# A change to a kernel

A Trainium2 kernel in raw Bass. Each change is traced through the code before it is run; then its result is given, and at the end why.

## The inputs

From the reference program:

~~~python
D_MODEL = 2048
BATCH = 1
SEQ = 256
DEPTH = 1
DEC_BATCH = 8
DEC_SEQ = 1
PAST_LEN = 2048
PAGE_SIZE = 128
F32 = jnp.float32
HEAD_DIM = 128
RET_HEADS = D_MODEL // (2 * HEAD_DIM)
NSA_HEADS = D_MODEL // (2 * HEAD_DIM)
NSA_KV_HEADS = 2
RET_W = RET_HEADS * HEAD_DIM
NSA_W = NSA_HEADS * HEAD_DIM
KV_W = NSA_KV_HEADS * HEAD_DIM
MIX_W = RET_W + NSA_W
RET_CHUNK = 128
RET_ROPE_THETA = 10000.0
ROPE_THETA = 500000.0
ROT_DIM = HEAD_DIM // 4
CMP_BLOCK = 64
SEL_TOPK = 16
WINDOW = 512
WIN_Q_BLOCK = 128
SEL_Q_BLOCK = 64
N_GROUPS = 4
EXPERTS_PER_GROUP = 8
N_EXPERTS = N_GROUPS * EXPERTS_PER_GROUP
EXPERT_TOPK = 2
D_EXPERT = 512
MOE_BLOCK = 128
LN_EPS = 1e-5
GN_EPS = 1e-5
NEG = -1e30
DEEPNORM_ALPHA = (2 * DEPTH) ** 0.25
DEEPNORM_BETA = (8 * DEPTH) ** -0.25
SPLITS = (RET_W, RET_W, RET_W, RET_W, NSA_W, KV_W, KV_W, KV_W, KV_W, KV_W, KV_W, NSA_HEADS * 3)
IN_W = sum(SPLITS)
kernel_name = 'retnet_nsa_hymba_hmoe_deepnorm_step'
~~~

The reference program's inputs, by name, type and shape:

~~~text
x_prompt: float32 [1, 256, 2048]
x_sample: float32 [8, 1, 2048]
cache_cmp_k: float32 [1, 160, 128, 2, 128]
cache_cmp_v: float32 [1, 160, 128, 2, 128]
cache_sel_k: float32 [1, 160, 128, 2, 128]
cache_sel_v: float32 [1, 160, 128, 2, 128]
cache_win_k: float32 [1, 8, 512, 2, 128]
cache_win_v: float32 [1, 8, 512, 2, 128]
state_ret: float32 [1, 8, 8, 128, 128]
page_table: int32 [8, 16]
w_in: float32 [1, 2048, 6680]
w_cmp_k: float32 [1, 64, 128]
w_cmp_v: float32 [1, 64, 128]
ret_gn_g: float32 [1, 1024]
w_o: float32 [1, 2048, 2048]
ln1_g: float32 [1, 2048]
ln1_b: float32 [1, 2048]
w_group: float32 [1, 2048, 4]
b_group: float32 [1, 4]
w_expert: float32 [1, 2048, 32]
b_expert: float32 [1, 32]
w_gate: float32 [1, 32, 2048, 512]
w_up: float32 [1, 32, 2048, 512]
w_down: float32 [1, 32, 512, 2048]
ln2_g: float32 [1, 2048]
ln2_b: float32 [1, 2048]
~~~

## The kernel

This version passes the check below. Parts that the changes do not touch are left out, as marked.

~~~python
from contextlib import ExitStack
import numpy as np
import concourse.bass as bass
from concourse import mybir
F32 = mybir.dt.float32
I32 = mybir.dt.int32
ALU = mybir.AluOpType
F32R = mybir.dt.float32r
ACT = mybir.ActivationFunctionType
AX_X = mybir.AxisListType.X
P = 128
D = 2048
KT = D // P
NP_TOK, NS_TOK = 256, 8
T = NP_TOK + NS_TOK
TOK = ((0, 128), (128, 128), (256, 8))
DH = 128
H = 8
KV = 2
# ... lines 20 to 24 left out
CHUNK = 512
# ... lines 26 to 31 left out
BS = 32
# ... lines 33 to 35 left out
NB = NE + N_WIDE
POSITION = tuple(e for e in range(NE) for _ in range(1 + (e in WIDE_AT)))
FIRST_BLOCK = tuple(POSITION.index(e) for e in range(NE))
BY_RANK = WIDE_AT + tuple(e for e in range(N_FIRST, NE) if e not in WIDE_AT) + tuple(range(N_FIRST))
STEPS = tuple((r, FIRST_BLOCK[BY_RANK[r]] - FIRST_BLOCK[BY_RANK[r - 1]] - 1) for r in range(1, NE)
# ... lines 41 to 46 stand in the diff
ALPHA = 2.0 ** 0.25
NEG = -1e30
EPS = 1e-5
RET_SCALE = DH ** -0.5
# ... lines 51 to 54 left out
def _layout(parts):
    at, places = 0, {}
    for name, a in parts:
        places[name] = (at, a.shape[1])
        at += a.shape[1]
    table = np.zeros((P, at), np.float32)
# ... lines 61 to 63 left out
def constants():
# ... lines 65 to 77 left out
    prompt = [
        ("ident", np.eye(P)), ("dmask", dmask), ("causal", causal),
# ... lines 80 to 85 left out
        ("eps", np.full((P, 1), EPS)),
# ... lines 87 to 89 left out
    router = [
        ("ident", np.eye(P)), ("eps", np.full((P, 1), EPS)),
# ... lines 92 to 141 left out
        self.base, self.at, self.end = base, first, end
# ... lines 143 to 154 left out
T_WIDE = 2 * P + BS
# ... lines 156 to 165 left out
N_TILES = 2 * len(GROUP_COLS)
Q_TILE, R_TILE = 12, 20
FRONT_SLOTS = 3
G_Q, G_RQ, G_RK, G_KV5, G_KVW, G_RV, G_RG = range(7)
N_WIN = 6
# ... lines 171 to 173 left out
N_UNITS, N_FRONT_UNITS = 32, 9
def phase_f(nc, a, o, m, sem):
    arena, ps, ft, cst = m.arena, m.ps, m.xt, m.cst
    _, CP = constants()[0]
    c_ = lambda n, r=P: cst[0:r, CP[n][0]:CP[n][0] + CP[n][1]]
    ident = c_("ident")
# ... lines 180 to 205 left out
    s_t, rows = m.s_t, m.rows
# ... lines 207 to 212 left out
    S = {n: sem(n) for n in names.split()}
# ... lines 214 to 224 left out
    with nc.Block() as block:
# ... lines 226 to 242 left out
        def _(pool):
# ... lines 244 to 251 left out
            for u in range(N_UNITS):
# ... lines 253 to 265 left out
                at = (g * 4 + rows8 // 2) * 2 + rows8 % 2
# ... lines 267 to 280 left out
        def _(act):
# ... lines 282 to 286 left out
            def tok_out(p):
                act.wait_ge(S["k_tok"], p + 1)
                A.copy(tok[:, p], ps[:, 2 + p % 2, :].rearrange("p (t c) -> p t c", t=2)).then_inc(S["tok_in"], 1)
# ... lines 290 to 293 left out
            def take_tile(n):
                act.wait_ge(S["tile_done"], n + 1)
                bank = ps[:, n % 2, 0:T]
                if n < 4:
                    A.copy(kt[:, n // 2, n % 2], bank).then_inc(S["a_free"], 1)
                elif n < 6:
                    A.copy(ck_t[:, n % 2], bank).then_inc(S["a_free"], 1)
                elif n < Q_TILE:
# ... lines 302 to 304 left out
                    A.copy(v_t[:, n % 2], bank[:, 0:NP_TOK]).then_inc(S["a_free"], 1)
                elif n < R_TILE:
# ... lines 307 to 309 left out
                    A.copy(q_t[:, i % 3], bank).then_inc(S["a_free"], 1)
                else:
                    r, j = (n - R_TILE) // 8, (n - R_TILE) % 8
                    h = 2 * r + j % 2
                    if j in (4, 5):
# ... lines 315 to 317 left out
                        A.copy(rv_t[:, j % 2], bank[:, 0:NP_TOK]).then_inc(S["a_free"], 1)
                    elif j in (6, 7):
# ... lines 320 to 322 left out
                        A.activation(rg_t[:, j % 2], bank[:, 0:NP_TOK], ACT.Silu).then_inc(S["a_free"], 1)
# ... lines 324 to 338 left out
            for n in range(N_TILES + 3):
                if n == 2:
                    act.wait_ge(S["gl_in"], 16)
                    act.wait_ge(S["zero_ready"], 2)
                    A.copy(w_gl[:, :, 0:NGL], gl_packed.rearrange("p (k n) -> p k n", k=KT)).then_inc(S["gl_wide"], 1)
# ... lines 344 to 355 left out
                if n == 10:
                    act.wait_ge(S["c4_ready"], 1)
                    A.copy(kc4, ps[:, 4, 0:8].rearrange("p (k b) -> p k b", k=KV))
                    A.copy(vc4[0:4, :], ps[0:4, 4, 256:512]).then_inc(S["c4_in"], 1)
                if n == 12:
                    act.wait_ge(S["gl_done"], 1)
                    A.copy(gl_sb, ps[:, 4, 0:T]).then_inc(S["gl_ev"], 1)
# ... lines 363 to 372 left out
                if Q_TILE + 3 <= n < R_TILE + 3:
                    act.wait_ge(S["n_pt"], n - Q_TILE - 2)
                    A.copy(prob_t[:, 0:512], ps[:, 4, :]).then_inc(S["a_pt"], 1)
# ... lines 376 to 381 left out
                if Q_TILE + 3 <= n < R_TILE + 3:
                    i = n - Q_TILE - 3
                    act.wait_ge(S["n_o"], i + 1)
                    A.copy(ft[:, H + i, 0:NP_TOK], ps[:, 7, 0:NP_TOK]).then_inc(S["n_out"], 1)
                if n >= R_TILE + 6:
                    r, j = (n - R_TILE) // 8, (n - R_TILE) % 8
                    if j in (6, 7):
                        h = 2 * r + j - 6
                        act.wait_ge(S["r_var"], h + 1)
                        A.activation(rstd[:, h % 2], agg[:, h % 2, :, 1], ACT.Sqrt, bias=c_("eps")).then_inc(S["r_std"], 1)
            act.wait_ge(S["s_rows"], 1)
            A.copy(rows[0:64, 0:3, :], ps[0:64, 2, 0:384].rearrange("p (g d) -> p g d", g=3))
            A.copy(rows[0:32, 3, :], ps[0:32, 2, 384:512]).then_inc(S["s_rows_in"], 1)
            act.wait_ge(S["s_rows_in"], 1)
            act.dma_start(m.ps_v.rearrange("s (h d) -> (s h) d", d=DH), rows[0:64, 0, :]).then_inc(S["s_kept"], 16)
            act.dma_start(m.kv5_d.rearrange("s x d -> (s x) d"), rows[0:64, 2, :]).then_inc(S["s_kept"], 16)
            act.dma_start(m.kvw_d.rearrange("s x d -> (s x) d"), rows[0:32, 3, :]).then_inc(S["s_kept"], 16)
# ... lines 399 to 407 left out
        def _(v):
# ... lines 409 to 418 left out
            def rope_full(n):
# ... lines 420 to 424 left out
                bank = ps[:, n % 2, 0:T]
# ... lines 426 to 445 left out
            def shares(i):
# ... lines 447 to 468 left out
            def normed(h):
                u = h % 2
                v.wait_ge(S["r_o"], h + 1)
                bank = ps[:, 4 + u]
# ... lines 473 to 487 left out
            def pool_unit(u):
# ... lines 489 to 492 left out
                rows = gath[:, g]
# ... lines 494 to 512 left out
            for n in range(N_TILES + 3):
# ... lines 514 to 539 left out
                late = n >= R_TILE + 5
# ... lines 541 to 558 left out
                units = 1 if 3 <= n < 3 + N_FRONT_UNITS or R_TILE < n < N_TILES and j not in (5, 6) else 0
# ... lines 560 to 564 left out
        def _(pe):
# ... lines 566 to 579 left out
            def to_rows(n, src):
# ... lines 581 to 583 left out
                for t in (0, 1):
                    at = t * 256 + kv * P
# ... lines 586 to 694 left out
            for n in range(N_TILES + 3):
                last_tile = n >= N_TILES
                r, j = (n - R_TILE) // 8, (n - R_TILE) % 8
                late = n >= R_TILE + 5
# ... lines 699 to 741 left out
            pe.transpose(ps[0:32, 2, 3 * P:4 * P], s_t[:, G_KVW, 0:32], ident).then_inc(S["s_rows"], 1)
# ... lines 743 to 750 left out
def phase_s(nc, a, o, m, sem):
    arena, ps, xt, ident, tr = m.arena, m.ps, m.xt, m.cst[:, 0:P], m.s_t
# ... lines 753 to 785 left out
    S = {n: sem(n) for n in names.split()}
# ... lines 787 to 789 left out
    with nc.Block() as block:
# ... lines 791 to 837 left out
        def _(act):
# ... lines 839 to 847 left out
            A.copy(kct.rearrange("p a b -> p (a b)"), ps[:, 1, :]).then_inc(S["s_kct_in"], 1)
# ... lines 849 to 852 left out
            def turned_probs(h):
                act.wait_ge(S["s_pt"], h + 1)
                A.copy(pt[:, h], ps[:, h, :].rearrange("p (j r) -> p j r", j=4)).then_inc(S["s_pt_a"], 1)
            def keep_out(q):
                act.wait_ge(S["s_vst"], 2 * q + 2)
                A.copy(outs[:, 2 * q:2 * q + 2, :], ps[:, 4 + q, :].rearrange("p (b d) -> p b d", b=2)).then_inc(S["s_out_a"], 1)
            for i in range(2 * NS_TOK):
                if i >= 2:
                    act.wait_ge(S["s_scored"], i - 1)
                for c in range(5):
                    n = 5 * i + c
                    act.wait_ge(S["s_turned"], n + 1)
                    A.copy(keys_t[:, i % 2, c], ps[:, 5 + n % 3, :]).then_inc(S["s_keys"], 1)
# ... lines 866 to 875 left out
            A.activation(std[0:64, :], agg[0:64, 1:2], ACT.Sqrt, bias=m.cst[0:64, CP["eps"][0]:CP["eps"][0] + 1]).then_inc(S["s_std"], 1)
            turned_probs(1)
            act.wait_ge(S["s_ft"], 1)
            A.copy(xt[:, 0:H, NP_TOK:T], ps[:, 2, 256:320].rearrange("p (s h) -> p h s", h=H)).then_inc(S["s_ftin"], 1)
            keep_out(2)
            act.wait_ge(S["s_ot"], 1)
            A.copy(xt[:, H:2 * H, NP_TOK:T], ps[:, 0, 0:64].rearrange("p (s h) -> p h s", h=H)).then_inc(S["s_fin"], 1)
# ... lines 883 to 885 left out
        def _(v):
# ... lines 887 to 911 left out
            def shares(h):
# ... lines 913 to 1002 left out
        def _(pe):
            id64 = ident[0:64, 0:64]
            def turns(i):
                b, kv = i // 2, i % 2
                for c in range(5):
# ... lines 1008 to 1014 left out
                    for j in range(4):
                        rows = pages[b % 4][:, 4 * c + j, :] if c < 4 else windows[:, b % N_WIN, j * KV * DH:(j + 1) * KV * DH]
                        last = pe.transpose(ps[:, 5 + n % 3, j * P:(j + 1) * P], rows[:, kv * DH:(kv + 1) * DH], ident)
                    last.then_inc(S["s_turned"], 1)
            def scores(i):
                b, kv = i // 2, i % 2
                h = b // 4
                first, final = b % 4 == 0 and kv == 0, b % 4 == 3 and kv == 1
# ... lines 1023 to 1035 left out
            def turn_peaks(h):
# ... lines 1037 to 1039 left out
                pe.transpose(ps[0:2, 3, 0:P], mx[:, h, :], ident).then_inc(S["s_mxt"], 1)
            def turn_back(h):
# ... lines 1042 to 1044 left out
                pe.transpose(ps[:, 3, 404:406], m_row[0:2, :], ident[0:2, 0:2]).then_inc(S["s_back"], 1)
# ... lines 1046 to 1076 left out
            def fold(q):
                pe.wait_ge(S["s_out_v" if q % 2 else "s_out_a"], q // 2 + 1)
                for b in (2 * q, 2 * q + 1):
                    for kv in range(KV):
                        at = 8 * b + 4 * kv
# ... lines 1082 to 1088 left out
            for i in range(2 * NS_TOK + 1):
                if i < 2 * NS_TOK:
                    turns(i)
                if i == 1:
# ... lines 1093 to 1098 left out
                    for h in (0, 1):
                        for br, new in ((0, [sk[:, 4 + kv, 4 * h:4 * h + 4] for kv in range(KV)]), (1, [wk[:, kv, 4 * h:4 * h + 4] for kv in range(KV)])):
                            at = 256 + 8 * h + 4 * br
                            for kv in range(KV):
                                last = pe.matmul(ps[0:32, 3, at:at + 4], q_kv[:, kv, 32 * h:32 * h + 32], new[kv], start=(kv == 0), stop=(kv == 1))
# ... lines 1104 to 1130 left out
            pe.transpose(ps[0:64, 2, 0:DH], ot_r, ident).then_inc(S["s_or"], 1)
# ... lines 1132 to 1149 left out
def phase_m(nc, a, o, m, sem):
    arena, ps, xt = m.arena, m.ps, m.xt
    _, _, (cr, CR) = constants()
    r_ = lambda n, r=P: m.cr[0:r, CR[n][0]:CR[n][0] + CR[n][1]]
    ident = r_("ident")
# ... lines 1155 to 1157 left out
    sums_y = view(arena, LN0, 2, D)
    w_r = view(arena, WR0, KT, NG + NE)
    n_lg = NG + NE
    lasting = Taker(arena, XT0 - 68, XT0)
    agg, rstd, shift, gb_x = lasting(3, 2), lasting(3), lasting(3), lasting(2, KT)
# ... lines 1163 to 1169 stand in the diff
    gb_r, cols = sm(2, KT), sm(2)
    spread, lg_t = top(2, n_lg), top(T)
    gb_in, diag = sm(P), sm(2, n_lg)
    bias, lg = sm(n_lg), sm(3, n_lg)
# ... lines 1174 to 1187 left out
    pick, pick_w, pick_1 = big(3, P), big(3, P), big(3, P)
    ye = big(D)
    versus, stepped = view(ye, 0, NE, NE), view(ye, 0, len(STEPS), NE)
    ge, listed = view(ye, 0, NOVER, NE), view(ye, NOVER * NE, NE - N_FIRST, NE)
    at_block, in_block, prod = view(ye, 1536, 3, NE), view(ye, 1632, 3, NE), view(ye, 1728, 2, 3, NE)
    sel_t = m.sel_t
# ... lines 1194 to 1200 stand in the diff
    wg = a["w_gate"].rearrange("e (p k) f -> e p k f", p=P)
    wu = a["w_up"].rearrange("e (p k) f -> e p k f", p=P)
    wd = a["w_down"].rearrange("e (u p j) f -> e u p j f", p=P, j=2)
# ... lines 1204 to 1220 left out
    last_use = {PLACE[c % NSLOT]: c for c in range(n_static)}
    by_use = sorted(range(NSLOT), key=lambda s: last_use[s])
    own, spare = by_use[0:5], by_use[5:]
# ... lines 1224 to 1230 stand in the diff
        free = (S["used"], last_use[s] + 1) if c < len(spare) else (S["o_used"], c - len(spare) + 1)
        return s, 16 * fills, free
    position = POSITION
    ends_position = [b + 1 == NB or position[b + 1] != position[b] for b in range(NB)]
    held = [b for b in range(NB) if not ends_position[b]]
    n_units = 9
    final = NB - 1
    assert NB % 4 == 2 and ends_position[final] and ends_position[final - 1]
# ... lines 1239 to 1242 left out
    def down_done(b):
        if b in held:
            return S["d_dn"], held.index(b) + 1
        return S["used"], n_wo + 12 * position[b] + 12
    h_by_k = [h[0:n, t].rearrange("p (k q) -> p k q", k=KT) for t, (_, n) in enumerate(TOK)]
    in_order = lambda t, n: h[0:n, t].rearrange("p (k q) -> p q k", k=KT)
    with nc.Block() as block:
# ... lines 1250 to 1253 left out
        def _(sp):
# ... lines 1255 to 1270 left out
            for e in range(NE):
# ... lines 1272 to 1276 left out
                for i in range(6):
# ... lines 1278 to 1282 left out
                    elif in_two(6 * e + i):
# ... lines 1284 to 1303 left out
            for half in (0, 1):
                sp.wait_ge(S["f_o"], half + 1)
                cols = slice(half * D // 2, (half + 1) * D // 2)
                sp.dma_start(o["y_p"][0, 0:P, cols], sums_y[:, 0, cols]).then_inc(S["f_st"], 16)
# ... lines 1308 to 1313 left out
        def _(pool):
            pool.wait_ge(S["d_ln_free"], 1)
            for j, name in enumerate(("ln1_g", "ln1_b")):
                for c in range(4):
                    pool.dma_start(ln_rows[BS * c:BS * c + 1, j, :], a[name][:, c * CHUNK:(c + 1) * CHUNK]).then_inc(S["d_ln"], 16)
# ... lines 1319 to 1324 left out
        def _(act):
# ... lines 1326 to 1336 left out
            for n in range(KT):
                act.wait_ge(S["c_tr"], n + 1)
                eight = slice(n * P // KT, (n + 1) * P // KT)
                for t in (0, 1):
                    A.copy(in_order(t, P)[:, eight, :], ps[:, 2 + n % 2, t * P:(t + 1) * P].rearrange("p (q k) -> p q k", k=KT))
                A.copy(in_order(2, NS_TOK)[:, eight, :], ps[0:NS_TOK, 2 + n % 2, 2 * P:3 * P].rearrange("p (q k) -> p q k", k=KT)).then_inc(S["c_rows_in"], 1)
            act.wait_ge(S["c_lt"], 1)
            A.copy(lg_t[0:n_lg, :], ps[0:n_lg, 4, 0:T]).then_inc(S["c_lt_in"], 1)
            act.wait_ge(S["c_mv"], 1)
            A.activation(rstd, agg[:, :, 1], ACT.Sqrt, bias=r_("eps")).then_inc(S["c_std"], 1)
# ... lines 1347 to 1351 left out
            for t, (t0, n) in enumerate(TOK):
                A.activation(h[0:n, t], h[0:n, t], ACT.Identity, bias=shift[0:n, t:t + 1], scale=rstd[0:n, t:t + 1]).then_inc(S["c_h"], 1)
            def gathered(b):
                act.wait_ge(S["d_gath"], b + 1)
                A.copy(xg.rearrange("p k q -> p (k q)"), ps[:, 2, :]).then_inc(S["d_xg"], 1)
# ... lines 1357 to 1359 left out
            def hidden_turned(b):
                act.wait_ge(S["d_ht"], b + 1)
                A.copy(hs.rearrange("p c u s -> p (c u s)"), ps[:, 1, 0:4 * BS]).then_inc(S["d_hs"], 1)
            def gates_turned(n, first, rows):
                act.wait_ge(S["d_turn"], n + 1)
                A.copy(sel_t[first:first + rows, 0:T], ps[0:rows, 5, 0:T]).then_inc(S["d_turned"], 1)
            def outputs(b, first):
                act.wait_ge(*down_done(b))
                for n in range(4):
                    last = A.copy(ye[first:first + BS, n * CHUNK:(n + 1) * CHUNK], ps[BS * n:BS * n + BS, 4, :])
                last.then_inc(S["d_ye"], 1)
            def over(i):
                with act.If(n_over > i):
                    act.wait_ge(S["o_gath"], i + 1)
                    A.copy(xg.rearrange("p k q -> p (k q)"), ps[:, 2, :]).then_inc(S["o_xg"], 1)
                    act.wait_ge(S["o_turn"], i + 1)
                    A.copy(sel_t[64:96, 0:T], ps[0:BS, 5, 0:T]).then_inc(S["o_turned"], 1)
                    act.wait_ge(S["o_used"], 12 * i + 8)
                    A.activation(hb[64:P, :], ps[0:64, 0, 0:2 * P], ACT.Silu).then_inc(S["o_sil"], 1)
                    act.wait_ge(S["o_ht"], i + 1)
                    A.copy(hs.rearrange("p c u s -> p (c u s)"), ps[:, 1, 0:4 * BS]).then_inc(S["o_hs"], 1)
                    act.wait_ge(S["o_used"], 12 * i + 12)
                    for n in range(4):
                        last = A.copy(ye[64:96, n * CHUNK:(n + 1) * CHUNK], ps[BS * n:BS * n + BS, 4, :])
                    last.then_inc(S["o_ye"], 1)
                    if i + 1 < NOVER:
                        over(i + 1)
            gathered(0)
            for b in range(NB):
                if b == HOIST:
# ... lines 1390 to 1397 stand in the diff
                hidden_turned(b)
                if b % 4 == 1 and b < final:
# ... lines 1400 to 1414 stand in the diff
                A.activation(shares[:, t, 0:4], total[:, t, :], ACT.Copy, scale=-1.0 / D, accum_out=less[:, t:t + 1]).then_inc(S["f_less"], 1)
            def deviation(t):
                act.wait_ge(S["f_less"], t + 1)
                A.activation(squares, sums_y[:, t], ACT.Square, bias=less[:, t:t + 1], accum_out=spread_of[:, t:t + 1]).then_inc(S["f_sq"], 1)
                act.wait_ge(S["f_sq"], t + 1)
                A.activation(rstd[:, t:t + 1], spread_of[:, t:t + 1], ACT.Sqrt, scale=1.0 / D, bias=r_("eps")).then_inc(S["f_std"], 1)
# ... lines 1421 to 1428 left out
            A.activation(s_rstd, ps[:, 1, 1:2], ACT.Sqrt, bias=r_("eps")).then_inc(S["f_sstd"], 1)
            deviation(1)
            for half in (0, 1):
                act.wait_ge(S["f_o"], half + 3)
                cols = slice(half * D // 2, (half + 1) * D // 2)
                act.dma_start(o["y_p"][0, P:2 * P, cols], sums_y[:, 1, cols]).then_inc(S["f_st"], 16)
        @block.vector
        def _(v):
            done = m.dve
            done.link(v.memset(agg, 1.0))
            done.link(v.memset(sel_t[:, T:T_WIDE], 0.0))
# ... lines 1440 to 1447 left out
            for j in (0, 1):
                last = v.tensor_scalar(diag[0:n_lg, j], ident[0:n_lg, 0:n_lg], cols[0:n_lg, j:j + 1], None, ALU.mult)
# ... lines 1450 to 1453 left out
            def row_stats(n):
                v.wait_ge(S["c_rows_in"], n + 1)
                for t, (_, rows) in enumerate(TOK):
                    last = v.bn_stats(stats[0:rows, t, n, :], in_order(t, rows)[:, n * P // KT:(n + 1) * P // KT, :])
# ... lines 1458 to 1467 left out
            for t, (_, n) in enumerate(TOK):
# ... lines 1469 to 1535 left out
            def select(of, first, at, n, over=None):
# ... lines 1537 to 1543 left out
                link(v.tensor_scalar(code_g, of, float(first), None, ALU.subtract), "o_code")
                for t, (_, rows) in enumerate(TOK):
                    iota = r_("slots", rows)[:, 0:n]
                    c0, c1 = code_g[0:rows, 0, t:t + 1], code_g[0:rows, 1, t:t + 1]
                    v.tensor_scalar(pick[0:rows, t, cols], iota, c0, None, ALU.is_equal)
                    v.tensor_scalar(pick_w[0:rows, t, cols], iota, c0, gate_w[0:rows, 0, t:t + 1], ALU.is_equal, ALU.mult)
                    last = v.tensor_scalar(pick_1[0:rows, t, cols], iota, c1, gate_w[0:rows, 1, t:t + 1], ALU.is_equal, ALU.mult)
                link(last, "o_eq")
                for t, (_, rows) in enumerate(TOK):
                    iota = r_("slots", rows)[:, 0:n]
                    c1 = code_g[0:rows, 1, t:t + 1]
                    v.scalar_tensor_tensor(pick[0:rows, t, cols], iota, c1, pick[0:rows, t, cols], ALU.is_equal, ALU.add)
                    last = v.tensor_tensor(pick_w[0:rows, t, cols], pick_w[0:rows, t, cols], pick_1[0:rows, t, cols], ALU.add)
                last.then_inc(S["d_sel" if over is None else "o_sel"], 1)
# ... lines 1558 to 1565 left out
            done.link(v.tensor_tensor(keys, counts, r_("counts"), ALU.mult))
            done.link(v.tensor_tensor(keys, keys, r_("key"), ALU.add))
# ... lines 1568 to 1599 left out
            def add_unit(u):
                if u < 8:
                    out = sums_y[:, u // 4, u % 4 * CHUNK:(u % 4 + 1) * CHUNK]
                else:
                    out = acc_s
                return v.tensor_tensor(out, out, ps[:, 5 + u % 3, :], ALU.add)
            def add_outputs(n):
# ... lines 1607 to 1612 stand in the diff
                for t, (_, n) in enumerate(TOK):
                    R = slice(0, n) if t < 2 else slice(BS * c, BS * c + n)
                    out = sums_y[R, t, chunk] if t < 2 else acc_s[R]
                    some = in_order(t, n)[:, c * CHUNK // KT:(c + 1) * CHUNK // KT, :]
# ... lines 1617 to 1622 left out
            done.link(v.tensor_tensor(listed[0:1], first_row(place), r_("starts", 1).unsqueeze(2).broadcast_to([1, NE - N_FIRST, NE]), ALU.is_equal))
            done.link(v.tensor_tensor(listed[0:1], listed[0:1], first_row(r_("experts")), ALU.mult))
# ... lines 1625 to 1645 left out
            done.link(v.tensor_tensor(ge[0:1], endb[0:1].unsqueeze(1).broadcast_to([1, NOVER, NE]),
                                      r_("over", 1).unsqueeze(2).broadcast_to([1, NOVER, NE]), ALU.is_le))
            done.link(v.tensor_reduce(over_f[0:1, 0:NOVER], ge[0:1], AX_X, ALU.add))
            done.link(v.tensor_scalar(over_f[0:1, 0:NOVER], over_f[0:1, 0:NOVER], float(NE - 1), None, ALU.min))
# ... lines 1650 to 1656 stand in the diff
            def over(i):
                with v.If(n_over > i):
                    if i:
                        v.wait_ge(S["o_turn"], i)
                        v.wait_ge(S["o_gath"], i)
                    select(ov_code, BS * i, 64, BS, i)
                    v.wait_ge(S["o_xt"], i + 1)
                    v.tensor_tensor(xs_4, turned_rows, per_row[0], ALU.mult).then_inc(S["o_xm"], 1)
                    v.wait_ge(S["o_xm"], i + 1)
                    v.tensor_tensor(xs_4, xs_4, per_row[1], ALU.add).then_inc(S["o_xs"], 1)
                    v.wait_ge(S["o_sil"], i + 1)
                    v.tensor_tensor(hb[64:P, :], hb[64:P, :], ps[64:P, 0, 0:2 * P], ALU.mult).then_inc(S["o_hb"], 1)
                    for u in range(n_units):
                        v.wait_ge(S["o_comb"], n_units * i + u + 1)
                        add_unit(u).then_inc(S["o_add"], 1)
                    if i + 1 < NOVER:
                        over(i + 1)
            for b in range(NB):
                if 1 <= b < 5:
                    residual(b - 1)
# ... lines 1677 to 1683 stand in the diff
                if b + 1 < NB:
                    turned(b + 1)
                if b % 4 == 2 and b // 4 + 1 < N_GROUP:
                    v.wait_ge(S["d_turn"], b // 4 + 1)
                    select(code, P * (b // 4 + 1), 0, P)
            over(0)
            def less_mean(t):
# ... lines 1691 to 1695 left out
                v.scalar_tensor_tensor(centred, sums_y[:, t], less[:, t:t + 1], ln2[0], ALU.add, ALU.mult).then_inc(S["f_sub"], 1)
            def normed(t):
# ... lines 1698 to 1701 left out
                for half in (0, 1):
                    cols = slice(half * D // 2, (half + 1) * D // 2)
                    v.scalar_tensor_tensor(sums_y[:, t, cols], centred[:, cols], rstd[:, t:t + 1], ln2[1][:, cols], ALU.mult, ALU.add).then_inc(S["f_o"], 1)
            v.wait_ge(S["f_comb"], 1)
# ... lines 1706 to 1712 stand in the diff
            less_mean(0)
            normed(0)
            less_mean(1)
# ... lines 1716 to 1718 left out
            done.link(v.scalar_tensor_tensor(acc_s, acc_s, s_nmean, ln_rows[:, 0, :], ALU.add, ALU.mult))
            v.scalar_tensor_tensor(acc_s, acc_s, s_rstd, ln_rows[:, 1, :], ALU.mult, ALU.add).then_inc(S["f_so"], 1)
            normed(1)
        @block.tensor
        def _(pe):
            def spare_products(count):
                for _ in range(count):
                    pe.matmul(ps[:, 7, :], ident, m.cr[:, 0:CHUNK], start=True, stop=True)
            def affine_turned():
                pe.wait_ge(S["c_in"], 112)
                pe.transpose(ps[:, 5, 0:2 * KT], gb_in[0:2 * KT, :], ident[0:2 * KT, 0:2 * KT]).then_inc(S["c_gbt"], 1)
# ... lines 1730 to 1734 left out
            def scale_column():
                pe.wait_ge(S["c_gw"], 1)
                for k in range(KT):
                    last = pe.matmul(ps[0:n_lg, 5, 64:65], w_r[:, k, :], r_("ones")[:, 0:1], start=(k == 0), stop=(k == KT - 1))
                last.then_inc(S["c_cols"], 1)
            def spread_columns():
                pe.wait_ge(S["c_diag"], 1)
                for j in (0, 1):
                    last = pe.matmul(ps[:, 5, 128 + j * n_lg:128 + (j + 1) * n_lg], r_("ones", n_lg), diag[0:n_lg, j], start=True, stop=True)
                last.then_inc(S["c_spread"], 1)
            def from_tile(n):
# ... lines 1746 to 1748 left out
                for t, (t0, rows) in enumerate(TOK):
                    last = pe.transpose(ps[0:rows, 2 + n % 2, t * P:(t + 1) * P], ht[:, n, t0:t0 + rows], ident)
# ... lines 1751 to 1774 left out
            for t, (t0, n) in enumerate(TOK):
                last = pe.matmul(ps[0:n, 5, t * n_lg:(t + 1) * n_lg], lg_t[0:n_lg, t0:t0 + n], ident[0:n_lg, 0:n_lg], start=True, stop=True)
# ... lines 1777 to 1779 left out
            for t in range(3):
                pe.matmul(ps[:, 5, 32 * t:32 * t + 32], r_("before"), both[:, t], start=True, stop=(t == 0))
                if t:
                    pe.matmul(ps[:, 5, 32 * t:32 * t + 32], r_("ones"), both[:, 0] if t == 1 else sums[:, 0], start=False, stop=True)
            pe.matmul(ps[:, 6, 32:64], r_("ones"), sums[:, 1], start=True, stop=True).then_inc(S["c_cum"], 1)
            spare_products(5)
            def gather(at):
                for t, (_, n) in enumerate(TOK):
                    for q in range(4):
                        last = pe.matmul(ps[BS * q:BS * q + BS, 2, :].rearrange("p (a c) -> p a c", a=4), pick[0:n, t, at:at + BS],
                                         h_by_k[t][:, 4 * q:4 * q + 4, :], start=(t == 0), stop=(t == 2))
                return last
            def turn():
                for q in range(4):
                    last = pe.transpose(ps[:, 3, q * P:(q + 1) * P], xg[:, q, :], ident)
                return last
            def turn_gates(at, width):
# ... lines 1797 to 1806 stand in the diff
                    if i and between:
                        between(i)
                    first = 4 * (i // 2) + i % 2
                    for full_sem, filled in landed[i]:
                        pe.wait_ge(full_sem, filled)
                    for kk in range(4):
                        k = 4 * i + kk
                        for q in range(4):
                            s, at = slots[first + 2 * (q // 2)], kk * CHUNK + q % 2 * (CHUNK // 2)
                            last = pe.matmul(ps[BS * q:BS * q + BS, 0, 0:CHUNK // 2], xs[:, kk * 4 + i, :], ring[:, s, at:at + CHUNK // 2],
# ... lines 1817 to 1822 left out
            def turn_hidden():
                for c in (0, 1):
                    last = pe.transpose(ps[:, 1, 2 * c * BS:(2 * c + 2) * BS], hb.rearrange("p (n c) -> p c n", c=2)[64:P, c, :], ident[64:P, 64:P])
                return last
            def down(slots, landed, release, freed):
                for f in range(4):
                    for full_sem, filled in landed[f]:
                        pe.wait_ge(full_sem, filled)
                    for n in range(4):
                        last = pe.matmul(ps[BS * n:BS * n + BS, 4, :], hs[:, f % 2, f // 2, :], ring[:, slots[f], n * CHUNK:(n + 1) * CHUNK],
# ... lines 1833 to 1836 left out
            def unit(u, rows, bank):
                if u < 8:
                    t0, n = TOK[u // 4]
                    return pe.matmul(ps[:, bank, :], sel_t[rows, t0:t0 + n], ye[rows, u % 4 * CHUNK:(u % 4 + 1) * CHUNK], start=True, stop=True)
                for c in range(4):
# ... lines 1842 to 1853 stand in the diff
            def spread(c):
                pe.wait_ge(S["d_ln"], 128)
                if c:
                    pe.wait_ge(S["d_ln_free"], c + 1)
                row = slice(BS * c, BS * c + 1)
# ... lines 1859 to 1864 stand in the diff
                        pe.wait_ge(S["f_y"], 1)
                    slots = [over_slot(12 * i + j)[0] for j in range(12)]
                    landed = [(full[s], over_slot(12 * i + j)[1]) for j, s in enumerate(slots)]
                    pe.wait_ge(S["o_sel"], i + 1)
                    gather(64).then_inc(S["o_gath"], 1)
                    if i:
                        pe.wait_ge(S["o_turned"], i)
                        pe.wait_ge(S["o_add"], n_units * i)
                    turn_gates(64, BS).then_inc(S["o_turn"], 1)
                    pe.wait_ge(S["o_xg"], i + 1)
                    turn().then_inc(S["o_xt"], 1)
                    pe.wait_ge(S["o_xs"], i + 1)
                    hidden(slots[0:8], [landed[0:4:2], landed[1:4:2], landed[4:8:2], landed[5:8:2]], True, S["o_used"])
                    pe.wait_ge(S["o_hb"], i + 1)
                    turn_hidden().then_inc(S["o_ht"], 1)
                    pe.wait_ge(S["o_hs"], i + 1)
                    down(slots[8:12], [landed[8 + f:9 + f] for f in range(4)], True, S["o_used"])
                    pe.wait_ge(S["o_ye"], i + 1)
                    pe.wait_ge(S["o_turned"], i + 1)
                    for u in range(n_units):
                        if n_units * i + u >= 3:
                            pe.wait_ge(S["o_add"], n_units * i + u - 2)
                        unit(u, slice(64, 96), 5 + u % 3).then_inc(S["o_comb"], 1)
                    pe.wait_ge(S["o_add"], n_units * (i + 1))
# ... lines 1889 to 1895 left out
            for b in range(NB):
                slots = [chunk_slot(position[b], j) for j in range(12)]
                landed = [pair_landed(position[b], i) for i in range(4)]
                release = ends_position[b]
                if b == HOIST:
# ... lines 1901 to 1913 stand in the diff
                if b + 1 < NB:
                    if (b + 1) % 4 == 0:
                        pe.wait_ge(S["d_sel"], (b + 1) // 4 + 2)
# ... lines 1917 to 1924 left out
                if b % 4 == 1 and b < final:
                    if b > 4:
                        pe.wait_ge(S["d_add"], n_units * (b // 4))
                    turn_gates(0, P).then_inc(S["d_turn"], 1)
                pe.wait_ge(S["d_hs"], b + 1)
                if b:
                    pe.wait_ge(S["d_ye"], b)
                last = down(slots[8:12], [down_landed(position[b], f) for f in range(4)], release, S["used"])
                if not release:
                    last.then_inc(S["d_dn"], 1)
                if b < 4:
# ... lines 1936 to 1959 stand in the diff
            pe.wait_ge(S["f_dev"], 2)
            pe.matmul(ps[:, 1, 1:2], same, s_mv[:, 1:2], start=True, stop=False)
            pe.matmul(ps[:, 1, 1:2], same, s_dev, start=False, stop=True).then_inc(S["f_var"], 1)
def trunk(nc, a, o, upto=9):
    with ExitStack() as ctx:
        m = Memory()
        keep_t = ctx.enter_context(nc.sbuf_tensor("keep", [P, KEEP], F32))
        m.arena = ctx.enter_context(nc.sbuf_tensor("arena", [P, END], F32))
        m.ps = ctx.enter_context(nc.psum_tensor("ps", [P, 8, 512], F32))
# ... lines 1969 to 1976 left out
        m.s_t, m.rows = m.small(7, 64), m.small(4, DH)
# ... lines 1978 to 1980 left out
        m.pages = [view(m.arena, at, NPAGE, KV * DH) for at in (24576, 28672, 8192, 0)]
# ... lines 1982 to 1992 left out
        m.sel_t, m.order = keep(T_WIDE), keep(NE - N_FIRST).bitcast(I32)
# ... lines 1994 to 2044 left out
~~~

## The check

Each version is built for the chip and then run in the instruction-level simulator with its race detector on. The run must end, and the outputs must be finite and agree with the reference within bounds. A version can fail by a data race, a semaphore race, a deadlock, NaN or inf, wrong values, a read of memory that it has not written, or a refusal by the build. The simulator fills memory that was never written with NaN and refuses most reads of bytes that still belong to an earlier tile.

## Change 1, to the kernel above

~~~diff
--- before.py
+++ after.py
@@ -41,6 +41,7 @@
               if FIRST_BLOCK[BY_RANK[r]] != FIRST_BLOCK[BY_RANK[r - 1]] + 1)
 N_GROUP = -(-NB // 4)
 SUM_BANK, SAMPLE_BANK = 4, 0
+PAIR_BANK = ((2, 5, 6, 7), (1, 3, 4, 5))
 HOIST = 6
 FAR = 65536.0
 SCALE = DH ** -0.5
@@ -1163,7 +1164,7 @@
     code, ov_code, gate_w = lasting(2, 3), lasting(2, 3), lasting(2, 3)
     code_g = lasting(2, 3)
     late = Taker(arena, WR0, XT0 - 452)
-    acc_s, ln_rows, sel_q, same = late(CHUNK), late(2, CHUNK), late(T_WIDE), late(P)
+    acc_s, ln_rows, same = late(CHUNK), late(2, CHUNK), late(P)
     fin, s_stat, s_mv, s_dev, s_nmean, s_rstd, same_32 = late(2, 4, 6), late(6), late(2), late(1), late(1), late(1), late(BS)
     sm, top = Taker(arena, TMP0, XT0 - 452), Taker(arena, XT0 - 452, XT0 - 68)
     stats = sm(3, KT, 6)
@@ -1194,7 +1195,7 @@
     names = (
         "c_in c_x0 c_x1 c_x2 c_x3 c_gbt c_gb c_bcol c_gw c_cols c_diag c_spread c_hp c_tr c_rows_in c_lt c_lt_in c_mv c_std c_h c_lg c_gx c_sub c_exp c_e c_cum c_order c_idx "
         "used d_sel d_gath d_xg d_xt d_xm d_xs d_gu d_sil d_hb d_ht d_hs d_dn d_ye d_turn d_turned d_comb d_add d_ln d_spread d_ln_free "
-        "o_code o_eq o_sel o_gath o_xg o_xt o_xm o_xs o_sil o_hb o_ht o_hs o_ye o_turn o_turned o_comb o_add o_used "
+        "d_pair d_paired o_code o_eq o_sel o_gath o_xg o_xt o_xm o_xs o_sil o_hb o_ht o_hs o_ye o_turn o_turned o_comb o_add o_used "
         "f_ln f_lnq f_y f_comb f_add f_total f_less f_sq f_std f_rs f_smv f_mean f_dev f_var f_sstd f_sub f_o f_so f_st ")
     S = {n: sem(n) for n in names.split()}
     full = m.full
@@ -1224,7 +1225,8 @@
     assert all(last_use[s] < final_first for s in own)
     ln2, squares, centred = [ring[:, s] for s in own[0:2]], ring[:, own[3]], ring[:, own[4]]
     ends = Taker(arena, own[2] * SLOT, (own[2] + 1) * SLOT)
-    yq, shares, total, less, spread_of = ends(CHUNK), ends(2, CHUNK), ends(2, 4), ends(2), ends(2)
+    yq, sel_q = [ends(CHUNK), ends(CHUNK)], [ends(T_WIDE), ends(T_WIDE)]
+    shares, total, less, spread_of = ends(2, 8), ends(2, 4), ends(2), ends(2)
     def over_slot(c):
         s = spare[c % len(spare)]
         fills = (s in PLACE[0:n_wo]) + 1 + c // len(spare)
@@ -1390,8 +1392,8 @@
                     n_over = extra(act)
                 if b == final:
                     act.wait_ge(S["d_turn"], N_GROUP)
-                    A.copy(sel_t[0:BS, 0:T], ps[0:BS, 5, 0:T])
-                    A.copy(sel_q[:, 0:T], ps[:, 6, 0:T]).then_inc(S["d_turned"], 1)
+                    A.copy(sel_q[0][:, 0:T], ps[:, 5, 0:T])
+                    A.copy(sel_q[1][:, 0:T], ps[:, 6, 0:T]).then_inc(S["d_turned"], 1)
                 hidden(b)
                 if b + 1 < NB:
                     gathered(b + 1)
@@ -1400,15 +1402,19 @@
                     gates_turned(b // 4, 0, P)
                 if b == 0:
                     act.wait_ge(S["c_idx"], 1)
-                if b < final:
+                if b < final - 1:
                     outputs(b, BS * (b % 4))
+                elif b < final:
+                    act.wait_ge(*down_done(b))
+                    A.copy(yq[0], ps[:, 4, :]).then_inc(S["d_ye"], 1)
             act.wait_ge(*down_done(final))
-            A.copy(yq, ps[:, 4, :]).then_inc(S["f_y"], 1)
+            A.copy(yq[1], ps[:, 4, :]).then_inc(S["f_y"], 1)
             over(0)
+            A.activation(shares[:, 0, 4:5], r_("eps"), ACT.Sqrt)
             def totals(t):
                 for c in range(4):
                     chunk = slice(c * CHUNK, (c + 1) * CHUNK)
-                    act.wait_ge(S["f_add" if t == 0 else "f_comb"], c + (1 if t == 0 else 2))
+                    act.wait_ge(S["f_add" if t == 0 else "f_comb"], c + (1 if t == 0 else 3))
                     src = sums_y[:, 0, chunk] if t == 0 else ps[:, SUM_BANK + c, :]
                     A.activation(squares[:, chunk] if t == 0 else sums_y[:, 1, chunk], src, ACT.Copy, accum_out=total[:, t, c:c + 1]).then_inc(S["f_total"], 1)
                 act.wait_ge(S["f_total"], 4 * t + 4)
@@ -1607,6 +1613,14 @@
                 for u in range(n_units):
                     v.wait_ge(S["d_comb"], n_units * n + u + 1)
                     add_unit(u).then_inc(S["d_add"], 1)
+            def own_added():
+                for t in (0, 1):
+                    v.wait_ge(S["d_pair"], t + 1)
+                    for c in range(4):
+                        out = sums_y[:, t, c * CHUNK:(c + 1) * CHUNK]
+                        v.tensor_tensor(out, out, ps[:, PAIR_BANK[t][c], :], ALU.add).then_inc(S["d_paired"], 1)
+                v.wait_ge(S["d_pair"], 3)
+                v.tensor_tensor(acc_s, acc_s, ps[:, PAIR_BANK[0][0], :], ALU.add).then_inc(S["d_paired"], 1)
             def residual(c):
                 chunk = slice(c * CHUNK, (c + 1) * CHUNK)
                 v.wait_ge(S["d_spread"], c + 1)
@@ -1650,7 +1664,6 @@
             done.link(v.tensor_copy(over_f[0:1, NOVER:NOVER + 1], endb[0:1, NE - 1:NE]))
             v.tensor_copy(m.over[0:1, :], over_f[0:1, :]).then_inc(S["c_idx"], 1)
             v.sem_inc(S["d_ln_free"], 1)
-            v.memset(sel_q[:, T:T_WIDE], 0.0)
             done.link(v.memset(acc_s, 0.0))
             done.link(v.tensor_reduce(same_32, ident.rearrange("p (a r) -> p r a", a=4), AX_X, ALU.add))
             done.link(v.tensor_scalar(same.rearrange("p (a r) -> p a r", a=4), same_32.unsqueeze(1).broadcast_to([P, 4, BS]), 0.25, None, ALU.mult))
@@ -1677,7 +1690,10 @@
                 if b == HOIST:
                     n_over = extra(v)
                 if b == final:
-                    add_outputs(N_GROUP - 1)
+                    for which in (0, 1):
+                        v.memset(sel_q[which][:, T:T_WIDE], 0.0)
+                    v.wait_ge(S["d_ye"], final)
+                    own_added()
                 elif b % 4 == 0 and b:
                     add_outputs(b // 4 - 1)
                 hidden(b)
@@ -1706,7 +1722,7 @@
             for c in range(4):
                 chunk = slice(c * CHUNK, (c + 1) * CHUNK)
                 v.tensor_tensor(sums_y[:, 0, chunk], sums_y[:, 0, chunk], ps[:, c, :], ALU.add).then_inc(S["f_add"], 1)
-            v.wait_ge(S["f_comb"], 6)
+            v.wait_ge(S["f_comb"], 2)
             done.link(v.tensor_tensor(acc_s, acc_s, ps[:, SAMPLE_BANK, :], ALU.add))
             done.link(v.bn_stats(s_stat, acc_s))
             v.bn_aggr(s_mv, s_stat).then_inc(S["f_smv"], 1)
@@ -1797,10 +1813,10 @@
                 for t, (t0, n) in enumerate(TOK):
                     last = pe.transpose(ps[0:width, 5, t0:t0 + n], pick_w[0:n, t, at:at + width], ident[0:n, 0:n])
                 return last
-            def repeat_gates(at):
+            def repeat_gates(at, bank):
                 for t, (t0, n) in enumerate(TOK):
                     for c in range(4):
-                        last = pe.matmul(ps[BS * c:BS * c + BS, 6, t0:t0 + n], pick_w[0:n, t, at:at + BS], ident[0:n, 0:n], start=True, stop=True)
+                        last = pe.matmul(ps[BS * c:BS * c + BS, bank, t0:t0 + n], pick_w[0:n, t, at:at + BS], ident[0:n, 0:n], start=True, stop=True)
                 return last
             def hidden(slots, landed, release, freed, between=None):
                 for i in range(4):
@@ -1842,12 +1858,12 @@
                     last = pe.matmul(ps[BS * c:BS * c + BS, bank, :], sel_t[rows, 2 * P:T_WIDE], ye[rows, c * CHUNK:(c + 1) * CHUNK],
                                      start=True, stop=True)
                 return last
-            def combine(n, n_ye, n_turned, rows, units=range(n_units)):
+            def combine(n, n_ye, n_turned, rows):
                 pe.wait_ge(S["d_ye"], n_ye)
                 pe.wait_ge(S["d_turned"], n_turned)
                 if n == 0:
                     pe.wait_ge(S["d_ln_free"], 5)
-                for u in units:
+                for u in range(n_units):
                     if n_units * n + u >= 3:
                         pe.wait_ge(S["d_add"], n_units * n + u - 2)
                     unit(u, rows, 5 + u % 3).then_inc(S["d_comb"], 1)
@@ -1859,6 +1875,27 @@
                 for j in (0, 1):
                     last = pe.matmul(ps[:, 6 + j, :], r_("ones")[row, :], ln_rows[row, j, :], start=True, stop=True)
                 last.then_inc(S["d_spread"], 1)
+            def own_rows(bank, which, t, c, start):
+                rows = slice(BS * c, BS * c + BS)
+                t0, n = TOK[t]
+                return pe.matmul(ps[:, bank, :], sel_q[which][rows, t0:t0 + n], yq[which][rows, :], start=start, stop=True)
+            def own_samples(bank, which):
+                for c in range(4):
+                    rows = slice(BS * c, BS * c + BS)
+                    last = pe.matmul(ps[rows, bank, :], sel_q[which][rows, 2 * P:T_WIDE], yq[which][rows, :], start=True, stop=True)
+                return last
+            def own_sums(i):
+                if i < 3:
+                    pe.wait_ge(S["d_ye"], final)
+                    pe.wait_ge(S["d_turned"], N_GROUP)
+                    for c in range(4):
+                        if i == 2 and c == 3:
+                            pe.wait_ge(S["d_paired"], 2)
+                        last = own_rows(PAIR_BANK[i - 1][c], 0, i - 1, c, True)
+                    last.then_inc(S["d_pair"], 1)
+                else:
+                    pe.wait_ge(S["d_paired"], 1)
+                    own_samples(PAIR_BANK[0][0], 0).then_inc(S["d_pair"], 1)
             def over(i):
                 with pe.If(n_over > i):
                     if i == 0:
@@ -1901,13 +1938,13 @@
                     n_over = extra(pe)
                 if b == final:
                     pe.wait_ge(S["d_add"], n_units * (N_GROUP - 1))
-                    turn_gates(0, BS)
-                    repeat_gates(BS).then_inc(S["d_turn"], 1)
+                    repeat_gates(0, 5)
+                    repeat_gates(BS, 6).then_inc(S["d_turn"], 1)
                 pe.wait_ge(S["d_xs"], b + 1)
                 if b:
                     pe.wait_ge(S["d_hb"], b)
                 last = hidden(slots[0:8], [landed[0:2], [], landed[2:4], []], release, S["used"],
-                              (lambda i: combine(N_GROUP - 1, final, N_GROUP, slice(0, BS), range(3 * i - 3, 3 * i))) if b == final else
+                              own_sums if b == final else
                               (lambda i: combine(b // 4 - 1, b, b // 4, slice(0, P)) if i == 2 else None) if b % 4 == 0 and b else None)
                 if not release:
                     last.then_inc(S["d_gu"], 1)
@@ -1936,24 +1973,18 @@
                     spread(b)
             over(0)
             pe.wait_ge(S["f_y"], 1)
-            def own_rows(bank, t, c, start):
-                rows = slice(BS * c, BS * c + BS)
-                t0, n = TOK[t]
-                return pe.matmul(ps[:, bank, :], sel_q[rows, t0:t0 + n], yq[rows, :], start=start, stop=True)
             def second_sum(c):
                 pe.matmul(ps[:, SUM_BANK + c, :], ident, sums_y[:, 1, c * CHUNK:(c + 1) * CHUNK], start=True, stop=False)
             for c in range(4):
-                last = own_rows(c, 0, c, True)
+                last = own_rows(c, 1, 0, c, True)
             last.then_inc(S["f_comb"], 1)
-            for c in range(4):
+            second_sum(0)
+            pe.wait_ge(S["f_add"], 1)
+            own_samples(SAMPLE_BANK, 1).then_inc(S["f_comb"], 1)
+            for c in range(1, 4):
                 second_sum(c)
             for c in range(4):
-                own_rows(SUM_BANK + c, 1, c, False).then_inc(S["f_comb"], 1)
-            pe.wait_ge(S["f_add"], 1)
-            for c in range(4):
-                rows = slice(BS * c, BS * c + BS)
-                last = pe.matmul(ps[rows, SAMPLE_BANK, :], sel_q[rows, 2 * P:T_WIDE], yq[rows, :], start=True, stop=True)
-            last.then_inc(S["f_comb"], 1)
+                own_rows(SUM_BANK + c, 1, 1, c, False).then_inc(S["f_comb"], 1)
             pe.wait_ge(S["f_add"], 2)
             pe.wait_ge(S["f_smv"], 1)
             pe.matmul(ps[:, 1, 0:1], same, s_mv[:, 0:1], start=True, stop=True).then_inc(S["f_mean"], 1)
~~~

### Trace

1. The hunks, in order.
- `PAIR_BANK` is added.
- `sel_q` leaves `late`.
- Semaphores `d_pair` and `d_paired` are added.
- `yq` and `sel_q` become pairs inside `ends`, which lies in ring slot `own[2]`. `shares` grows to (2, 8).
- ACT at `final` copies banks 5 and 6 into `sel_q[0]` and `sel_q[1]`.
- ACT at `final - 1` copies bank 4 into `yq[0]` instead of `ye`. At `final` it fills `yq[1]`, then runs a Sqrt into `shares[:, 0, 4:5]`. The `totals(1)` wait rises by one.
- Vector gains `own_added`. The early `sel_q` memset goes, and two memsets appear at `b == final`. The `f_comb` wait drops from 6 to 2.
- PE: `repeat_gates` takes a bank, `combine` loses `units`, `own_rows` moves up and takes `which`, `own_samples` and `own_sums` are added, and the tail is reordered.

2. Space in `ends`: yq 1024, sel_q 2*288 = 576, shares 16, total 8, less 2, spread_of 2, so 1628 floats. A slot holds 2048, as the index `kk * CHUNK + ...` with kk up to 3 shows. It fits.

3. Banks in `own_sums`. PE calls it for i = 1, 2, 3 (`if i and between`).
- i = 1 writes banks 2, 5, 6, 7. Bank 2 held the gather for `final`, whose reader finished before `d_xs` reached `b + 1`. Banks 5 and 6 held gates, closed by `d_turned` at N_GROUP. Bank 7 is closed by `d_add` at 9*(N_GROUP-1).
- i = 2 writes 1, 3, 4, 5. Bank 1 was copied before `d_hs` reached final, and bank 3 was consumed before `d_xs`. Bank 4 is closed by `d_ye` at final. Bank 5 waits `d_paired` 2, which is Vector's add for c = 1, the reader of bank 5.
- i = 3 reuses bank 2 after `d_paired` 1.
- Bank 0 keeps the hidden accumulation and is not touched.

4. Does the next writer of banks 1 and 4 overtake `own_added`? `own_added` precedes `hidden(final)` on Vector, and `turn_hidden` waits on that block's `d_hb`. Banks 1, 3 and 4 are therefore read first. Closed.

5. Deadlock check. At `final`, Vector waits `d_ye` final (ACT, end of iteration final-1), then `d_pair` 1, 2, 3. PE supplies these inside `hidden(final)`, needing `d_turned`, which ACT raises before its own `hidden(final)`. PE's `d_xs` for `final` comes from `turned(final)` in Vector's previous iteration. No cycle appears.

6. Counts. Removing the last `combine` leaves `d_comb` and `d_add` at 9*(N_GROUP-1), matching PE's wait. Since NB % 4 == 2, `final - 1` is a multiple of 4 and combines group N_GROUP-2, so all remaining groups are covered. `d_ye` still increments once for every block below final.

7. The tail. `f_comb` is 1 after four rows, 2 after samples, and 3 to 6 for the second sums. ACT waits c + 3, and Vector waits 2 before reading bank 0. The bank 0 samples follow `f_add` 1, the read of bank 0. `second_sum(0)` writes bank 4 after `f_y`, when ACT has copied it. Consistent.

8. Who writes `sel_q` before it is read? Columns 0:264 come from ACT after `d_turn` N_GROUP. Columns 264:288 come from Vector's memset, ordered before `d_paired` 1 and so before `own_samples` at i = 3. The first reads find written data. The two engines' column ranges are disjoint.

9. The new home is a weight slot, so who still uses `own[2]`? ACT's `yq[0]` copy follows `down_done(final - 1)`, which covers every chunk of that position. ACT's `sel_q` copies follow `d_turn`, raised by PE after `down(final - 1)`; the Trainium skill's TensorE page states that matmuls complete in program order. Both are safe given `assert all(last_use[s] < final_first for s in own)`.

10. The memset differs:
`v.memset(sel_q[which][:, T:T_WIDE], 0.0)` stands before `v.wait_ge(S["d_ye"], final)`. What Vector has met by then is `hidden(final - 1)` and `turned(final)`. The former implies that block's gate and up chunks are used. The latter follows PE's transposed rows for `final`; its printed neighbourhood, `if b + 1 < NB:` ahead of `last = down(...)`, puts that transpose before `down(final - 1)`, though lines 1917 to 1924 are left out. Nothing printed makes Vector wait for chunks 8 to 11 of position final-1.

11. Does `own[2]` hold one of those chunks? Slots repeat modulo NSLOT, so sorted last uses are n_static-NSLOT onward, and `own[2]` has n_static-NSLOT+2. With twelve chunks in the final position, the assertion on five slots needs NSLOT >= 17.
- At 17, `own[2]` is chunk n_static-15, chunk 9 of the preceding position, a down chunk.
- At 18 it is chunk 8, also down.
- At 19 it is chunk 7, a gate or up chunk, already used.

NSLOT itself is left out. Estimated neighbours are h 6144 floats, sums_y 4096, xt 4224, late and temporaries about 2500, and constants and kept tiles about 1000. These leave roughly 35000 of 53248 floats (208 KiB usable, by the Trainium skill's SBUF page), or 17 slots. Five owned slots beside twelve final chunks also make 17.

12. With 17 slots, the slot's last contents are rows for `down(final - 1)`, f = 1: `ring[:, slots[f], n * CHUNK:(n + 1) * CHUNK]`. `sel_q[0]` begins at offset 1024, so the memset hits 1288:1312, and the second hits 1576:1600. PE reads these in the n = 2 and n = 3 matmuls. Vector can reach the memset while PE waits for `d_hs`, for the chunk to land, or is inside `down`. The DMA filling the slot is likewise unordered with the memset. The old memset wrote to `late`, where no such reader existed.

13. The Sqrt into `shares[:, 0, 4:5]` follows `f_y` on ACT, reads a constant, and writes a column nobody reads. Harmless.

14. Weighing: banks, counts and the tail close. The one open access is the memset into `own[2]`, ahead of the wait that would have ordered it after the down products of block final-1. The forecast is a data race between Vector's write and PE's reads (or the fill), conditional on the slot count being 17 or 18.

Verdict before the run: it fails with a data race (chance of passing: 34 in 100).

### Result

The version failed with a data race.

~~~text
RaceCondition: Single-core race (core 0)
WRITE(arena) without proper synchronization with prior op READ(arena) which is PE instruction #5627, but this WRITE is only synchronized with PE instructions through #5620.
Prior Instruction I-13650 :  PE Matmult out=[dt.float32@ps_set+264192:[[4096, 32], [1, 512]]] in=[dt.float32@arena_set+27648:[[52040, 128], [1, 512]], dt.float32@arena_set+47684:[[52040, 128], [1, 32]]] start_tensor_calc=False stop_tensor_calc=False tile_size=(128, 32) tile_position=(0, 64) 
Current Instruction I-8501 : DVE Memset out=[dt.float32@arena_set+27912:[[52040, 128], [1, 24]]] mode=Const constant=0 
~~~

## Trying a fix

Step 12 found this: the DVE memset of `sel_q[0][:, T:T_WIDE]` at 27912 is 27648 plus 264, inside PE #5627's 512-wide read for n = 2. Synchronization reaches only #5620. Both memsets must follow `v.wait_ge(S["d_ye"], final)`, which follows all down products of block final-1.

~~~diff
--- before.py
+++ after.py
@@ -1691,7 +1691,7 @@
                     n_over = extra(v)
                 if b == final:
+                    v.wait_ge(S["d_ye"], final)
                     for which in (0, 1):
                         v.memset(sel_q[which][:, T:T_WIDE], 0.0)
-                    v.wait_ge(S["d_ye"], final)
                     own_added()
                 elif b % 4 == 0 and b:
~~~

ACT raises the last counted `d_ye` after `down_done(final - 1)`, so PE's reads and the fill they waited for precede both memsets. The zeros still precede the add that raises `d_paired` to 1, hence both sample products. The wait already stood there, so no new cycle or count arises. The remaining risk is a second fault, in the reused banks or in left-out lines, that this race hid; the printed waits appear to close the banks. Chance of passing: 87 in 100.

The patched version passed the check.

The run confirms that moving the `d_ye` wait above the memsets clears the race, in the simulator only, since the patched version was not run on a chip. It cures the order and keeps the whole change. It gives up the overlap of two small memsets with `down(final - 1)`. "must follow" is too strong: waiting on `down_done(final - 1)` would also order them. The message shows the first memset only.

## Why change 1 failed

The deciding rule comes from the code and the message: a reused slot may be written only after its last reader. Before the change the memset wrote to `late`, and what `ends` held in the slot was written later, as with ACT's copy into `yq` after `down_done(final)`.

A chip could be harmed: the Trainium skill's overview says engines run independently and calls unsynchronised access to one memory a real hazard. Zeros could replace down weights before PE reads them (not run).

The trace in hindsight. Step 10 decided it, and step 12 named the same pair; the message bears both out. Step 1 is false where it says that `shares` grows: the diff shrinks it from `ends(2, CHUNK)` to `ends(2, 8)`. Nothing in the forecast rests on that, and step 2 counts the new size rightly.

Step 11 rested on a left-out NSLOT and a rough space estimate. The result confirms a down product still reading `own[2]`. `start_tensor_calc=False` rules out f = 0 if the left-out start expression is true there only, which leaves 17 of the slot counts in step 11. Step 10 also leaned on lines left out around PE's transpose.

Step 12's unordered fill is not shown by the message; in the patched version the `d_ye` wait covers it too, since the down products waited for the chunk. The closed doubts on banks, counts and the tail agree with the patched version, in the simulator only.

To carry over. When a buffer moves into a recycled weight slot, check every writer of it, small memsets included, for a wait that covers the slot's last reader. A wait one line below the write does not count.
